# A change to a kernel

A Trainium2 kernel in Tile. Each change is traced through the code before it is run; then its result is given, and at the end why.

## The inputs

From the reference program:

~~~python
D_MODEL = 2048
BATCH = 1
SEQ = 256
DEPTH = 1
MEM_LEN = 256
DA_HEADS = 4
DA_HEAD_DIM = 128
DA_V_DIM = 2 * DA_HEAD_DIM
RET_HEADS = 4
RET_QK_DIM = 128
RET_V_DIM = 256
MIX_WIDTH = DA_HEADS * DA_V_DIM + RET_HEADS * RET_V_DIM
COL_SIZES = (
    DA_HEADS * 2 * DA_HEAD_DIM,
    DA_HEADS * 2 * DA_HEAD_DIM,
    DA_HEADS * DA_V_DIM,
    RET_HEADS * RET_QK_DIM,
    RET_HEADS * RET_QK_DIM,
    RET_HEADS * RET_V_DIM,
    RET_HEADS * RET_V_DIM,
)
IN_COLS = sum(COL_SIZES)
XATTN_HEADS = 4
XATTN_HEAD_DIM = D_MODEL // XATTN_HEADS
D_FF = ((8 * D_MODEL + 3 * 256 - 1) // (3 * 256)) * 256
BLOCK = 128
CHUNK = 128
NORM_EPS = 1e-6
NEG_INF = -1e30
D_MIX = D_MODEL
GM_WIDTH = D_MIX // 2
LRU_WIDTH = D_MIX - GM_WIDTH
GM_HEADS = 8
GM_HEAD_DIM = GM_WIDTH // GM_HEADS
LRU_HEADS = 8
LRU_BLOCK = LRU_WIDTH // LRU_HEADS
LRU_CONV = 4
LRU_C = 8.0
FFN_MULT = 3
D_FF_2 = FFN_MULT * D_MODEL
FFN_CONV = 3
IN_COLS_2 = 2 * GM_WIDTH + 2 * LRU_WIDTH
RMS_EPS = 1e-6
def setup_inputs(seed=0):
    out = dict(first_inputs(seed))
    for name, value in second_inputs(seed + 1).items():
        if name != "x":
            out[name + "_2"] = value
    return out
def setup_inputs(seed=0):
    import zlib
    import numpy as np
    out = dict(_drawn_inputs(seed))
    spreads = {}
    factors = {'lambda_q1': 5.186,
     'da_subln_g': 4.008,
     'norm_x_g': 8.0,
     'norm_mem_g': 8.0,
     'norm_ffn_g': 3.709,
     'gm_v_g_2': 3.795,
     'gm_v_b_2': 21.742,
     'lru_ba_2': 26.86,
     'lru_bx_2': 8.0,
     'ffn_conv_b_2': 4.709}
    for name, (base, spread) in spreads.items():
        noise = np.random.default_rng([zlib.crc32(name.encode()), seed]).standard_normal(out[name].shape)
        drawn = base * np.exp(spread * noise) if base else spread * noise
        out[name] = __import__('jax').numpy.asarray(drawn.astype(out[name].dtype))
    for name, factor in factors.items():
        out[name] = (out[name] * factor).astype(out[name].dtype)
    return out
~~~

## The kernel

This version passes the check below.

~~~python
import math
from contextlib import ExitStack, nullcontext
import concourse.bass as bass
import concourse.tile as tile
from concourse import mybir
from concourse._compat import with_exitstack
F32 = mybir.dt.float32
F32R = mybir.dt.float32r
I32 = mybir.dt.int32
AF = mybir.ActivationFunctionType
ALU = mybir.AluOpType
AX = mybir.AxisListType
PSUM = bass.MemoryType.PSUM
P = 128
S = 256
D = 2048
KT = D // P
EPS = 1e-6
LN_EPS = 1e-5
LOOKAHEAD = 4
PARTS = [(0, 4), (4, 8), (8, 11)]
KINDS = "NSNSNSNN"
PARTS2 = [(0, 4), (4, 8), (8, 12)]
KINDS2 = "NNSNNSNN"
KINDS_DOWN = "NNNSNSNN"
TAIL = 5
_COLS = [
    ("norm_mix_g", 16), ("norm_x_g", 16), ("norm_mem_g", 16), ("norm_ffn_g", 16),
    ("norm_f_g", 16), ("norm1_g_2", 16), ("norm2_g_2", 16), ("final_g_2", 16),
    ("da_subln_g", 2), ("lru_conv_w_2", 32), ("lru_conv_b_2", 8), ("lru_ba_2", 8),
    ("lru_bx_2", 8), ("lru_lambda_2", 8), ("gm_out_g_2", 8), ("lru_out_g_2", 8),
    ("ffn_conv_w_2", 288), ("ffn_conv_b_2", 96),
    ("gm_bs_2", 8),
    ("lambda_q1", 1), ("lambda_q2", 1), ("lambda_k1", 1), ("lambda_k2", 1),
]
_OFF = {}
_n = 0
for _name, _w in _COLS:
    _OFF[_name] = _n
    _n += _w
NPAR = _n
@with_exitstack
def tile_kernel(ctx, tc, x, xT, mem, memT, par, alibi, rdecay, ident_d, bc_rows, gm_wsT,
                lru_wa, lru_wx, w_in_f, w_in_t, w_o, w_xq, w_xk, w_xv, w_xo, w_gu, w_down,
                w_in2_f, w_in2_t, w_out2, w_uv, w_down2, w_down2_t, out):
    nc = tc.nc
    V, A, T, G = nc.vector, nc.scalar, nc.tensor, nc.gpsimd
    cpool = ctx.enter_context(tc.tile_pool(name="cpool", bufs=1))
    wraw = ctx.enter_context(tc.tile_pool(name="wraw", bufs=3))
    wsum = ctx.enter_context(tc.tile_pool(name="wsum", bufs=2))
    whi = ctx.enter_context(tc.tile_pool(name="whi", bufs=5))
    wlo = ctx.enter_context(tc.tile_pool(name="wlo", bufs=5))
    tpool = ctx.enter_context(tc.tile_pool(name="tpool", bufs=54))
    spool = ctx.enter_context(tc.tile_pool(name="spool", bufs=8))
    psg = ctx.enter_context(tc.tile_pool(name="psg", bufs=4, space=PSUM))
    pss = ctx.enter_context(tc.tile_pool(name="pss", bufs=4, space=PSUM))
    cnt = [0]
    def nm(s):
        cnt[0] += 1
        return f"{s}_{cnt[0]}"
    def ft():
        return tpool.tile([P, 2, S], F32, tag="t", name=nm("f"))
    def rt():
        return tpool.tile([P, 2, S], F32R, tag="t", name=nm("r"))
    def flat(f):
        return f.rearrange("p a b -> p (a b)")
    class Pair:
        def __init__(self, joined):
            self.t = [rt(), rt()]
            self.joined = joined
        def hi(self, k):
            return self.t[k][:, 0, :] if self.joined else self.t[0][:, k, :]
        def lo(self, k):
            return self.t[k][:, 1, :] if self.joined else self.t[1][:, k, :]
        def both(self, k):
            return flat(self.t[k])
        def blk(self, k, t):
            return self.hi(k)[:, t * P:(t + 1) * P], self.lo(k)[:, t * P:(t + 1) * P]
        def fill(self, src, gcols=None):
            if gcols is None and not self.joined:
                split(self.t[0], self.t[1], src)
            else:
                for k in range(2):
                    split(self.hi(k), self.lo(k), src[:, k, :], None if gcols is None else gcols[k])
            return self
    class Quad:
        def __init__(self, kind, src, gcols=None, psum=True):
            f = ft() if psum else src
            if gcols is not None:
                for k in range(2):
                    A.activation(f[:, k, :], src[:, k, :], AF.Identity, scale=gcols[k])
            elif psum:
                A.copy(f, src)
            self.raw = [rt(), rt()]
            split(self.raw[0], self.raw[1], f)
            A1, A2 = f[:, :, 0:P], f[:, :, P:]
            e = ft()
            if kind == "D":
                x = rt()
                V.tensor_tensor(e[:, :, 0:P], A1, A2, ALU.subtract)
                split(x[:, :, 0:P], x[:, :, P:], e[:, :, 0:P])
                self.x = [x[:, :, 0:P], x[:, :, P:]]
            else:
                b = e.rearrange("p a (b n) -> p (a b) n", b=2)
                V.tensor_tensor(b[:, 0, :], A2[:, 0, :], A2[:, 1, :], ALU.add)
                V.tensor_tensor(b[:, 2, :], A2[:, 0, :], A1[:, 0, :], ALU.subtract)
                V.tensor_tensor(b[:, 1, :], A1[:, 0, :], b[:, 0, :], ALU.subtract)
                V.tensor_tensor(b[:, 3, :], A1[:, 1, :], b[:, 1, :], ALU.add)
                x = [rt(), rt()]
                split(x[0], x[1], e)
                self.x = [t.rearrange("p a (b n) -> p (a b) n", b=2) for t in x]
        def blk(self, k, t):
            return [r[:, k, t * P:(t + 1) * P] for r in self.raw]
        def diff(self, k):
            return [r[:, k, :] for r in self.x]
        def sums(self, i):
            return [r[:, i, :] for r in self.x]
    def st(n=2):
        return spool.tile([P, 8], F32, tag="s", name=nm("s"), bufs=32)[:, :n]
    def gps():
        return psg.tile([P, 512], F32, tag="g", name=nm("pg"))
    def sps():
        return pss.tile([P, 512], F32, tag="p", name=nm("pp"))
    pr = cpool.tile([P, NPAR], F32, name="pr")
    xt = cpool.tile([P, 2, D], F32, name="xt")
    ident = cpool.tile([P, P], F32, name="ident")
    ones = cpool.tile([P, P], F32, name="ones")
    nc.sync.dma_start(out=pr[:, 0:16], in_=par[:, 0:16])
    mhalf = cpool.tile([P, 2], F32, name="mhalf")
    V.memset(ones, 1.0)
    V.memset(mhalf, -0.5)
    A.activation(st(1), mhalf[:, 0:1], AF.Square)
    def col(name, i=0):
        o = _OFF[name] + i
        return pr[:, o:o + 1]
    def cols(name, i, n):
        o = _OFF[name] + i
        return pr[:, o:o + n]
    def split(hi, lo, src, gcol=None):
        if gcol is None:
            A.copy(hi, src)
            V.tensor_tensor(lo, src, hi.bitcast(F32), ALU.subtract)
        else:
            A.activation(hi, src, AF.Identity, scale=gcol)
            V.scalar_tensor_tensor(lo, src, gcol, hi.bitcast(F32), ALU.mult, ALU.subtract)
    def xpose_split(src, c, gcols=None, joined=False, quad=None):
        pt = sps().rearrange("p (k s) -> p k s", k=2)
        for k in range(2):
            for t in range(2):
                T.transpose(pt[:, k, t * P:(t + 1) * P], src[t][:, c + k * P:c + (k + 1) * P], ident)
        if quad is not None:
            return Quad(quad, pt, gcols)
        return Pair(joined).fill(pt, gcols)
    def mm3(out, lh, rh, start, stop):
        T.matmul(out, lhsT=lh[0], rhs=rh[0], start=start, stop=False)
        T.matmul(out, lhsT=lh[0], rhs=rh[1], start=False, stop=False)
        T.matmul(out, lhsT=lh[1], rhs=rh[0], start=False, stop=stop)
    def rsqrt(v, n):
        y = st(n)
        G.tensor_tensor(y, v, mhalf[:, :n], ALU.pow)
        return y
    class Sq:
        def __init__(self, pieces):
            self.n = pieces
            self.acc = spool.tile([P, 2, 8], F32, tag="sq", name=nm("sq"), bufs=8)[:, :, :pieces]
        def add(self, t, i, ap):
            junk = spool.tile([P, 512], F32, tag="junk", name=nm("junk"), bufs=1)[:, :ap.shape[-1]]
            A.activation(junk, ap, AF.Square, accum_out=self.acc[:, t, i:i + 1])
        def mean(self, n):
            v = st()
            V.tensor_reduce(v, self.acc, AX.X, ALU.add)
            return v
        def rstd(self, n, eps=EPS):
            v = self.mean(n)
            V.tensor_scalar(v, v, 1.0 / n, eps, ALU.mult, ALU.add)
            return rsqrt(v, 2)
    def rows(c):
        d = flat(ft())[:, 0:S]
        for t in range(2):
            V.tensor_scalar(d[:, t * P:(t + 1) * P], ident, c[:, t:t + 1], None, ALU.mult)
        ps = sps()
        T.matmul(ps[:, 0:S], lhsT=ones, rhs=d, start=True, stop=True)
        r = spool.tile([P, S], F32, tag="rows", name=nm("rows"), bufs=3)
        A.copy(r, ps[:, 0:S])
        return r
    def bc2(r):
        return r.unsqueeze(1).to_broadcast([P, 2, S])
    seq = [(w_in_f, 0, u) for u in range(2)]
    for i in range(2):
        seq += [(w_in_f, g, u) for g in (2 * i, 2 * i + 1, 4 + 2 * i, 5 + 2 * i) for u in range(2)
                if g > 0]
        seq += [(w_in_t, i, u) for u in range(4)]
    seq += [(w_in_f, g, u) for g in range(8, 12) for u in range(2)]
    seq += [(w_in_t, g, u) for g in range(2, 6) for u in range(4)]
    seq += [(w_o, g, u) for g in range(4) for u in range(4)]
    seq += [(w_xk, g, u) for g in range(8) for u in range(2)]
    seq += [(w_xv, g, u) for g in range(4) for u in range(4)]
    seq += [(w_xq, g, u) for g in range(8) for u in range(2)]
    seq += [(w_xo, g, u) for g in range(4) for u in range(4)]
    for g0, g1 in PARTS:
        seq += [(w_gu, g, u) for g in range(g0, g1) for u in range(8)]
        seq += [(w_down, g, u) for g in range(2) for u in range(2 * g0, 2 * g1)]
    seq += [(w_in2_t, 2 + g, u) for g in range(2) for u in range(4)]
    seq += [(w_in2_f, 4 + g, u) for g in range(4) for u in range(2)]
    seq += [(w_in2_f, g, u) for g in range(4) for u in range(2)]
    seq += [(w_in2_t, g, u) for g in range(2) for u in range(4)]
    seq += [(w_out2, g, u) for g in range(4) for u in range(4)]
    for g0, g1 in PARTS2:
        seq += [(w_uv, g, u) for g in range(g0, g1) for u in range(8)]
        seq += [(w_down2, g, u) for g in range(2) for u in range(2 * g0, 2 * g1)] if g0 < PARTS2[-1][0] else []
    g0, g1 = PARTS2[-1]
    seq += [(w_down2, 0, u) for u in range(2 * g0, 2 * g1)]
    seq += [(w_down2_t, g, u) for g in range(2) for u in range(g1 - g0)]
    feed = []
    pos = [0, 0]
    def kind(w, u):
        if w is w_down or w is w_down2:
            return KINDS_DOWN[u % 8] if u < 2 * (PARTS if w is w_down else PARTS2)[-1][0] else "N"
        return KINDS[u] if w is w_gu else KINDS2[u] if w is w_uv else "N"
    pieces = [(w, g, u, i) for w, g, u in seq for i in ((0, 1) if kind(w, u) == "N" else "acbd")]
    raws, last, sums, behind = [], [None], {}, [None]
    def fetch():
        w, g, u = seq[pos[0]]
        raw = wraw.tile([P, 2048], F32, tag="w", name=nm("w"))
        n = 2 if pos[0] == 0 else 1
        for i in range(n):
            c = slice(2048 // n * i, 2048 // n * (i + 1))
            last[0] = nc.sync.dma_start(out=raw[:, c], in_=w[g, u][:, c])
        raws.append(raw)
        pos[0] += 1
    def push():
        w, g, u, i = pieces[pos[1]]
        if not raws:
            fetch()
        raw = raws[0]
        if i in (1, "d"):
            raws.pop(0)
        pos[1] += 1
        if pos[1] > len(pieces) - TAIL:
            hi, lo = [flat(rt()) for _ in range(2)], [flat(rt()) for _ in range(2)]
            for k in range(2):
                split(hi[k], lo[k], raw[:, 1024 * i + 512 * k:1024 * i + 512 * k + 512])
        else:
            if i == "c":
                hi, lo = flat(rt()), flat(rt())
            else:
                hi = whi.tile([P, 1024], F32R, tag="h", name=nm("wh"))
                lo = wlo.tile([P, 1024], F32R, tag="l", name=nm("wl"))
            b = raw.rearrange("p (b n) -> p b n", n=512)
            if i == "a":
                sums["b"] = wsum.tile([P, 2, 512], F32, tag="t", name=nm("wt"))
                with tc.issue_after(behind[0]) if behind[0] is not None else nullcontext():
                    V.tensor_tensor(sums["b"], b[:, 3:4, :].to_broadcast([P, 2, 512]), b[:, 0:3:2, :],
                                    ALU.subtract)
            if i == "c":
                d = sums["d"] = wsum.tile([P, 2, 512], F32, tag="t", name=nm("wt"))
                V.tensor_tensor(d[:, 0, :], sums["b"][:, 0, :], b[:, 2, :], ALU.subtract)
                V.tensor_tensor(d[:, 1, :], d[:, 0, :], b[:, 1, :], ALU.add)
            if i in ("b", "d"):
                src = sums.pop(i).rearrange("p b n -> p (b n)")
            else:
                src = raw[:, {0: slice(0, 1024), 1: slice(1024, 2048), "a": slice(0, 1024),
                              "c": slice(1024, 1536)}[i]]
            split(hi, lo, src)
        feed.append((w, g, u, i, hi, lo))
    def half(w, g, u, i, n):
        while pos[1] < len(pieces) and len(feed) < 1 + LOOKAHEAD:
            push()
        w_, g_, u_, i_, hi, lo = feed.pop(0)
        assert w_ is w and (g_, u_, i_) == (g, u, i)
        if isinstance(hi, list):
            return hi, lo
        return [[t[:, k * n:(k + 1) * n] for k in range(t.shape[-1] // n)] for t in (hi, lo)]
    bg = []
    def tick():
        for g in list(bg):
            try:
                next(g)
            except StopIteration:
                bg.remove(g)
    def spawn(gen, delay=0):
        def late():
            for _ in range(delay):
                yield
            yield from gen
        bg.append(late())
    def need(lst, i):
        while lst[i] is None:
            assert bg
            tick()
        return lst[i]
    def gemm_fm(wap, g, acts):
        ps = [gps(), gps()]
        nu = len(acts) // 4
        for u in range(nu):
            for h in range(2):
                hi, lo = half(wap, g, u, h, 256)
                ops = [need(acts, 4 * u + 2 * h + k // 2) for k in range(4)]
                begin, end = u == 0 and h == 0, u == nu - 1 and h == 1
                def full(m, k, stop):
                    T.matmul(ps[m], lhsT=hi[k][:, m * P:(m + 1) * P], rhs=ops[k].both(k % 2),
                             start=begin and k == 0, stop=stop, skip_group_check=True)
                def low(m, k):
                    T.matmul(ps[m][:, S:], lhsT=lo[k][:, m * P:(m + 1) * P], rhs=ops[k].hi(k % 2),
                             start=False, stop=False, skip_group_check=True)
                for m in range(2):
                    wide_first = begin or (m == 0 and not end)
                    if wide_first:
                        for k in range(4):
                            full(m, k, False)
                    for k in range(4):
                        low(m, k)
                    if not wide_first:
                        for k in range(4):
                            full(m, k, end and k == 3)
                tick()
        return ps
    def gemm_tm(wap, g, acts, k0=0, ps=None, tail=0):
        if ps is None:
            ps = [gps(), gps()]
        nu = len(acts) // 2
        later = []
        for u in range(nu):
            for h in range(2):
                hi, lo = half(wap, g, k0 + u, h, 512)
                a = need(acts, 2 * u + h)
                def part(t, u=u, h=h, hi=hi, lo=lo, a=a):
                    tsl = slice(t * P, (t + 1) * P)
                    for k in range(2):
                        mm3(ps[t], (a.hi(k)[:, tsl], a.lo(k)[:, tsl]), (hi[k], lo[k]),
                            u == 0 and h == 0 and k == 0, u == nu - 1 and h == 1 and k == 1)
                part(0)
                if 2 * u + h < 2 * nu - tail:
                    part(1)
                else:
                    later.append(part)
                tick()
        if tail:
            return lambda: [f(1) for f in later]
        return ps
    def gemm_q(wap, g, acts, sums_done):
        M = [None] * 8
        n = len(acts)
        ks = [kind(wap, u) for u in range(n)]
        total = {m: sum(1 if k == "S" else 2 if m in (2, 3, 4, 5) else 0 for k in ks) for m in range(1, 8)}
        done = [0] * 8
        def prod(m, a, b):
            if M[m] is None:
                M[m] = gps() if m in (2, 3, 4, 5) else sps()
            done[m] += 1
            mm3(M[m], a, b, done[m] == 1, done[m] == total[m])
        for u in range(n):
            a = need(acts, u)
            if ks[u] == "N":
                plan = [(0, [(2, 0, 0, 0), (2, 0, 1, 1), (4, 1, 0, 0), (4, 1, 1, 1)]),
                        (1, [(5, 1, 1, 0), (5, 1, 0, 1), (3, "D", 1, 0), (3, "D", 0, 1)])]
                for i, ops in plan:
                    hi, lo = half(wap, g, u, i, 512)
                    for m, t, k, b in ops:
                        prod(m, a.diff(k) if t == "D" else a.blk(k, t), (hi[b], lo[b]))
                    tick()
            else:
                plan = [("a", [(1, a.blk(0, 0), 0), (2, a.blk(1, 0), 1)]),
                        ("c", [(3, a.sums(3), 0)]),
                        ("b", [(5, a.sums(0), 0), (7, a.sums(2), 1)]),
                        ("d", [(6, a.sums(1), 0), (4, a.blk(1, 1), 1)])]
                for i, ops in plan:
                    hi, lo = half(wap, g, u, i, 512)
                    for m, x, b in ops:
                        prod(m, x, (hi[b], lo[b]))
                    if i in "cd":
                        tick()
                if "S" not in ks[u + 1:]:
                    sums_done(M)
        return M
    def gemm_sum(wap, g, acts, k0, sums_done):
        M = {}
        n = len(acts)
        ks = [kind(wap, k0 + u) for u in range(n)]
        first, end = ks.index("S") if "S" in ks else n, n - ks[::-1].index("S") if "S" in ks else 0
        ns, nn = ks.count("S"), ks.count("N")
        total = {11: 2 * nn + ns, 12: 2 * nn + ns, 21: 2 * nn + ns, 22: 2 * nn, 1: ns, 5: ns, 6: ns, 7: ns}
        done = dict.fromkeys(total, 0)
        def prod(m, a, b):
            if m not in M:
                M[m] = gps() if m > 10 else sps()
            done[m] += 1
            mm3(M[m], a, b, done[m] == 1, done[m] == total[m])
        for u in range(n):
            if u == first:
                for v in range(first, end):
                    need(acts, v)
            a = need(acts, u)
            if ks[u] == "N":
                plan = [(0, [(11, a.blk(0, 0), 0), (11, a.blk(1, 0), 1), (21, a.blk(0, 1), 0), (21, a.blk(1, 1), 1)]),
                        (1, [(22, a.blk(1, 1), 0), (22, a.blk(0, 1), 1), (12, a.blk(1, 0), 0), (12, a.blk(0, 0), 1)])]
            else:
                plan = [("a", [(1, a.blk(0, 0), 0), (11, a.blk(1, 0), 1)]),
                        ("c", [(12, a.sums(3), 0)]),
                        ("b", [(5, a.sums(0), 0), (7, a.sums(2), 1)]),
                        ("d", [(6, a.sums(1), 0), (21, a.blk(1, 1), 1)])]
            for i, ops in plan:
                hi, lo = half(wap, g, k0 + u, i, 512)
                for m, x, b in ops:
                    prod(m, x, (hi[b], lo[b]))
                if not first <= u < end:
                    tick()
            if u == end - 1:
                sums_done(M)
        return M
    def quad_group(wap, g, acts):
        m, u2, u3 = flat(ft()), flat(ft()), flat(ft())
        def early(M):
            A.copy(m, M[1])
            V.tensor_tensor(u2, M[6], m, ALU.add)
            V.tensor_tensor(u3, M[7], u2, ALU.add)
        M = gemm_q(wap, g, acts, early)
        s = [flat(ft()), flat(ft())]
        def finish(then):
            V.tensor_tensor(s[0], M[2], m, ALU.add)
            then(0)
            behind[0] = V.tensor_tensor(s[1], M[4], u3, ALU.add).ins
            then(1)
            V.tensor_tensor(u2, M[5], u2, ALU.add)
            V.tensor_tensor(u3, M[5], u3, ALU.add)
            V.tensor_tensor(u2, M[3], u2, ALU.add)
            return [u2, u3]
        return s, finish
    def evac_fm(ps, r):
        f = ft()
        for m in range(2):
            A.copy(f[:, m, :], ps[m][:, S:])
            V.tensor_tensor(f[:, m, :], ps[m][:, 0:S], f[:, m, :], ALU.add)
        V.tensor_tensor(f, f, bc2(need(r, 0)), ALU.mult)
        return f
    def evac_tm(ps, c, func=AF.Identity):
        res = []
        for t in range(2):
            f = flat(ft())
            A.activation(f, ps[t], func, scale=need(c, 0)[:, t:t + 1])
            res.append(f)
        return res
    def evac_split(ps, c):
        res = []
        for t in range(2):
            hi, lo = flat(rt()), flat(rt())
            split(hi, lo, ps[t], need(c, 0)[:, t:t + 1])
            res.append((hi, lo))
        return res
    def xs(t, g):
        return xt[:, t, 512 * g:512 * g + 512]
    xrow = [xt[:, 0, :], xt[:, 1, :]]
    def add_x(ps, g):
        for t in range(2):
            V.tensor_tensor(xs(t, g), xs(t, g), ps[t], ALU.add)
    def add_quads(wap, g, acts, k0):
        def early(M):
            m, u2, u3, v = (flat(ft()) for _ in range(4))
            A.copy(m, M[1])
            V.tensor_tensor(u2, M[6], m, ALU.add)
            V.tensor_tensor(u3, M[7], u2, ALU.add)
            V.tensor_tensor(u2, M[5], u2, ALU.add)
            V.tensor_tensor(v, M[5], u3, ALU.add)
            for x, f in zip(parts, (m, u3, v, u2)):
                V.tensor_tensor(x, x, f, ALU.add)
        parts = [xs(0, 2 * g), xs(1, 2 * g), xs(1, 2 * g + 1), xs(0, 2 * g + 1)]
        M = gemm_sum(wap, g, acts, k0, early)
        for x, i in zip(parts, (11, 21, 22, 12)):
            V.tensor_tensor(x, x, M[i], ALU.add)
    def operands(g, acts, gcols, kinds=None):
        for p in range(2):
            c = 4 * g + 2 * p
            acts[2 * g + p] = xpose_split(xrow, P * c, [gcols[:, c + j:c + j + 1] for j in range(2)], True,
                                          None if kinds is None else kinds[2 * g + p].replace("N", "D"))
            yield
    def next_in(g, acts, sq, gcols, after=None, kinds=None):
        if acts is not None:
            for _ in operands(g, acts, gcols, kinds):
                pass
        for t in range(2):
            sq.add(t, g, xs(t, g))
        if after is not None:
            after(g)
        yield
    def stats(sq, rc, rr=None):
        rc[0] = sq.rstd(D)
        if rr is not None:
            yield
            rr[0] = rows(rc[0])
        yield
    def load(src, p):
        f = ft()
        nc.sync.dma_start(out=f, in_=src[:, 2 * p:2 * p + 2, :])
        return f
    def load_split(f, gname, p, sq):
        a = Pair(True).fill(f, [col(gname, 2 * p + j) for j in range(2)])
        if sq is not None:
            square(f, sq)
        return a
    def square(f, sq):
        s = ft()
        A.activation(s, f, AF.Square)
        sq.append(s)
    def sum_squares(sq, eng):
        while len(sq) > 1:
            eng.tensor_tensor(sq[0], sq[0], sq.pop(1), ALU.add)
    def col_stats(sq, n):
        tot = sps()
        for t in range(2):
            for j in range(2):
                T.matmul(tot[:, t:t + 1], lhsT=sq[:, j, t * P:(t + 1) * P],
                         rhs=ones[:, 0:1], start=(j == 0), stop=(j == 1))
        v = st()
        V.tensor_scalar(v, tot[:, 0:2], 1.0 / n, EPS, ALU.mult, ALU.add)
        return rsqrt(v, 2)
    fs, h_a, sq1 = [], [None] * 8, []
    def x_gen():
        n = m = 0
        for step in "LWLLSWLLS,SWLLS,SLSQQ,SSQQQQQQ":
            if step == "L":
                fs.append(load(xT, len(fs)))
            elif step == "W":
                fetch()
            elif step == "S":
                h_a[n] = load_split(fs[n], "norm_mix_g", n, None)
                n += 1
            elif step == "Q":
                square(fs[m], sq1)
                sum_squares(sq1, V)
                m += 1
            else:
                yield
    spawn(x_gen())
    tick()
    nc.sync.dma_start(out=ident, in_=ident_d)
    nc.sync.dma_start(out=pr[:, 16:], in_=par[:, 16:])
    def big(src):
        a = [ft(), ft()]
        for i in range(2):
            nc.sync.dma_start(out=a[i], in_=src[:, 2 * i:2 * i + 2, :])
        return a
    ps_q = gemm_fm(w_in_f, 0, h_a)
    al = big(alibi)
    rs1c = [col_stats(sq1[0], D)]
    rs1 = [rows(rs1c[0])]
    lam_init = 0.8 - 0.6 * math.exp(-0.3 * 0)
    neglam = cpool.tile([P, 1], F32, name="neglam")
    gda = cpool.tile([P, 2], F32, name="gda")
    def lambda_gen():
        lp = st()
        V.tensor_tensor(lp, cols("lambda_q1", 0, 2), cols("lambda_k1", 0, 2), ALU.mult)
        V.tensor_scalar(gda, cols("da_subln_g", 0, 2), 1.0 - lam_init, None, ALU.mult)
        yield
        lps = sps()
        T.matmul(lps[:, 0:2], lhsT=ones, rhs=lp, start=True, stop=True)
        le = st()
        A.activation(le, lps[:, 0:2], AF.Exp)
        yield
        V.scalar_tensor_tensor(neglam, le[:, 0:1], -1.0, le[:, 1:2], ALU.mult, ALU.add)
        V.tensor_scalar(neglam, neglam, -lam_init, None, ALU.add)
        yield
    def av_stage(pT, v, off):
        po = sps().rearrange("p (t e) -> p t e", t=2)
        es = slice(off, off + 256)
        mm3(po[:, 0, :], parts(pT, slice(0, P)), parts(v[0], es), True, True)
        mm3(po[:, 1, :], parts(pT, slice(P, 2 * P)), parts(v[0], es), True, False)
        mm3(po[:, 1, :], parts(pT, slice(2 * P, 3 * P)), parts(v[1], es), False, True)
        sq = Sq(1)
        for t in range(2):
            sq.add(t, 0, po[:, t, :])
        vv = st()
        V.tensor_scalar(vv, sq.acc[:, :, 0], 1.0 / 256, EPS, ALU.mult, ALU.add)
        rr = rsqrt(vv, 2)
        o = ft()
        for t in range(2):
            A.activation(o[:, t, :], po[:, t, :], AF.Identity, scale=rr[:, t:t + 1])
        return o
    def parts(pair, sl):
        return [w[:, sl] for w in pair]
    def split_new(src):
        hi, lo = (flat(rt())[:, :src.shape[-1]] for _ in range(2))
        split(hi, lo, src)
        return hi, lo
    mixed = [None] * 8
    def diff_head(h, q, k, v):
        scs, sms = [], []
        for qt in range(2):
            nk = P * (qt + 1)
            ps = sps()[:, 0:2 * nk].rearrange("p (c k) -> p c k", c=2)
            for c in range(2):
                mm3(ps[:, c, :], parts((q.hi(c), q.lo(c)), slice(qt * P, (qt + 1) * P)),
                    parts((k.hi(c), k.lo(c)), slice(0, nk)), True, True)
            sc = ft()[:, :, 0:nk]
            V.scalar_tensor_tensor(sc, ps, P ** -0.5,
                                   al[h // 2][:, h % 2, S - nk:S].unsqueeze(1).to_broadcast([P, 2, nk]),
                                   ALU.mult, ALU.add)
            mx = st()
            V.tensor_reduce(mx, sc, AX.X, ALU.max, negate=True)
            sm = st()
            for c in range(2):
                A.activation(sc[:, c, :], sc[:, c, :], AF.Exp, bias=mx[:, c:c + 1],
                             accum_out=sm[:, c:c + 1])
            scs.append(sc)
            sms.append(sm)
            yield
        for sc, sm in zip(scs, sms):
            rc = st()
            V.reciprocal(rc, sm)
            V.tensor_tensor(rc[:, 1:2], rc[:, 1:2], neglam, ALU.mult)
            V.tensor_scalar(sc[:, 0, :], sc[:, 0, :], rc[:, 0:1], None, ALU.mult)
            V.scalar_tensor_tensor(sc[:, 0, :], sc[:, 1, :], rc[:, 1:2], sc[:, 0, :],
                                   ALU.mult, ALU.add)
        yield
        pT_ps = sps()
        for qt in range(2):
            for kt in range(qt + 1):
                T.transpose(pT_ps[:, (qt + kt) * P:(qt + kt + 1) * P],
                            scs[qt][:, 0, kt * P:(kt + 1) * P], ident)
        pT = split_new(pT_ps[:, 0:3 * P])
        yield
        o = av_stage(pT, v, (h % 2) * 256)
        yield
        yield
        yield
        mixed[h] = xpose_split([o[:, 0, :], o[:, 1, :]], 0, [gda[:, 0:1], gda[:, 1:2]])
        yield
    spawn(lambda_gen())
    for i in range(2):
        q, k = [None] * 2, [None] * 2
        for j in range(2):
            q[j] = Pair(False).fill(evac_fm(ps_q if i + j == 0 else gemm_fm(w_in_f, 2 * i + j, h_a), rs1))
        for j in range(2):
            k[j] = Pair(False).fill(evac_fm(gemm_fm(w_in_f, 4 + 2 * i + j, h_a), rs1))
        v = evac_split(gemm_tm(w_in_t, i, h_a), rs1c)
        for j in range(2):
            spawn(diff_head(2 * i + j, q[j], k[j], v), 3 * j)
    rp, ro = [None] * 4, [None] * 4
    def ret_scores(h, q, k):
        ps = sps()
        mm3(ps[:, 0:S], parts(k, slice(0, P)), q, True, True)
        mm3(ps[:, S:S + P], parts(k, slice(P, S)), parts(q, slice(P, S)), True, True)
        f = flat(ft())[:, 0:3 * P]
        V.tensor_tensor(f[:, 0:S], ps[:, 0:S], rd[h // 2][:, h % 2, :], ALU.mult)
        V.tensor_tensor(f[:, S:S + P], ps[:, S:S + P], rd[h // 2][:, h % 2, 0:P], ALU.mult)
        pT = split_new(f)
        rp[h] = pT
        yield
    def ret_av(h, v):
        ro[h] = av_stage(rp[h], v, (h % 2) * 256)
        yield
    def ret_gate(h, sr):
        for t in range(2):
            V.tensor_tensor(ro[h][:, t, :], ro[h][:, t, :], sr[t][:, 256 * (h % 2):256 * (h % 2) + 256],
                            ALU.mult)
        yield
        mixed[4 + h] = xpose_split([ro[h][:, 0, :], ro[h][:, 1, :]], 0)
        yield
    rq = [Pair(False).fill(evac_fm(gemm_fm(w_in_f, 8 + j, h_a), rs1)) for j in range(2)]
    rk = [None] * 2
    for j in range(2):
        rk[j] = Pair(False).fill(evac_fm(gemm_fm(w_in_f, 10 + j, h_a), rs1))
        if j == 0:
            rd = big(rdecay)
        for i in range(2):
            spawn(ret_scores(2 * j + i, (rq[j].hi(i), rq[j].lo(i)), (rk[j].hi(i), rk[j].lo(i))), i)
    for i in range(2):
        v = evac_split(gemm_tm(w_in_t, 2 + i, h_a), rs1c)
        for j in range(2):
            spawn(ret_av(2 * i + j, v), 2 * j)
    with tc.issue_after(last[0].ins):
        for t in range(2):
            nc.sync.dma_start(out=xt[:, t, :], in_=x[t])
    for i in range(2):
        sr = evac_tm(gemm_tm(w_in_t, 4 + i, h_a), rs1c, AF.Silu)
        for j in range(2):
            spawn(ret_gate(2 * i + j, sr), j)
    hm_a, sqm = [None] * 8, []
    rsmc, rsm = [None], [None]
    def mem_gen():
        fm = [load(memT, p) for p in range(2)]
        yield
        yield
        for p in range(KT // 2):
            hm_a[p] = load_split(fm[p], "norm_mem_g", p, sqm)
            sum_squares(sqm, G)
            if p + 2 < KT // 2:
                fm.append(load(memT, p + 2))
            yield
        yield
        yield
        rsmc[0] = col_stats(sqm[0], D)
        yield
        rsm[0] = rows(rsmc[0])
        yield
    spawn(mem_gen(), 2)
    sqx = Sq(4)
    hx_a = [None] * 8
    rsxc, rsx = [None], [None]
    for g in range(4):
        add_x(gemm_tm(w_o, g, mixed), g)
        spawn(next_in(g, None, sqx, None), 1)
    def chain(gens):
        for g in gens:
            yield from g
    xk = []
    for g in range(8):
        ps = gemm_fm(w_xk, g, hm_a)
        if g == 1:
            spawn(stats(sqx, rsxc, rsx))
        xk.append(Pair(False).fill(evac_fm(ps, rsm)))
    xv = []
    for g in range(4):
        if g == 3:
            spawn(chain([operands(i, hx_a, cols("norm_x_g", 0, 16)) for i in range(4)]))
        xv.append(evac_split(gemm_tm(w_xv, g, hm_a), rsmc))
    xo = [None] * 8
    def x_head(g, q, k, v):
        ps = sps().rearrange("p (t k) -> p t k", t=2)
        for t in range(2):
            for m in range(4):
                a, b = q[m // 2], k[m // 2]
                mm3(ps[:, t, :], parts((a.hi(m % 2), a.lo(m % 2)), slice(t * P, (t + 1) * P)),
                    (b.hi(m % 2), b.lo(m % 2)), m == 0, m == 3)
        mx = st()
        V.tensor_reduce(mx, ps, AX.X, ALU.max)
        V.tensor_scalar(mx, mx, -(512 ** -0.5), None, ALU.mult)
        sm = st()
        e = ft()
        for t in range(2):
            A.activation(e[:, t, :], ps[:, t, :], AF.Exp, bias=mx[:, t:t + 1], scale=512 ** -0.5,
                         accum_out=sm[:, t:t + 1])
        yield
        rc = st()
        V.reciprocal(rc, sm)
        for t in range(2):
            V.tensor_scalar(e[:, t, :], e[:, t, :], rc[:, t:t + 1], None, ALU.mult)
        yield
        pt = sps().rearrange("p (k q) -> p k q", k=2)
        for kt in range(2):
            for t in range(2):
                T.transpose(pt[:, kt, t * P:(t + 1) * P], e[:, t, kt * P:(kt + 1) * P], ident)
        pT = Pair(False).fill(pt)
        yield
        for mp in range(2):
            po = sps().rearrange("p (m q) -> p m q", m=2)
            for m in range(2):
                c = (2 * mp + m) * P
                for kt in range(2):
                    mm3(po[:, m, :], parts(v[kt], slice(c, c + P)), (pT.hi(kt), pT.lo(kt)),
                        kt == 0, kt == 1)
            xo[2 * g + mp] = Pair(False).fill(po)
            yield
    for g in range(4):
        xq = [Pair(False).fill(evac_fm(gemm_fm(w_xq, 2 * g + j, hx_a), rsx)) for j in range(2)]
        spawn(x_head(g, xq, xk[2 * g:2 * g + 2], xv[g]), 1)
    sqf = Sq(4)
    hf_a = [None] * 8
    rsf = [None]
    for g in range(4):
        add_x(gemm_tm(w_xo, g, xo), g)
        spawn(next_in(g, hf_a, sqf, cols("norm_ffn_g", 0, 16), None, KINDS), 1)
    gg = cpool.tile([P, 16], F32, name="gg")
    V.tensor_tensor(gg, cols("norm_f_g", 0, 16), cols("norm1_g_2", 0, 16), ALU.mult)
    sq_f, sq_1 = Sq(4), Sq(4)
    h2_a = [None] * 8
    def ffn_pairs(s, acts, i, sums):
        for p in range(2):
            strassen = sums and KINDS_DOWN[i + p] == "S"
            acts[i + p] = xpose_split(s, 256 * p, quad="S" if strassen else None)
            yield
    def second_norm(g):
        gf = flat(ft())
        nc.sync.dma_start(out=gf, in_=bc_rows[g].partition_broadcast(P))
        for t in range(2):
            V.tensor_tensor(xs(t, g), xs(t, g), gf, ALU.mult)
            sq_1.add(t, g, xs(t, g))
    for g0, g1 in PARTS:
        last_part = g1 == PARTS[-1][1]
        acts = [None] * (2 * (g1 - g0))
        for g in range(g0, g1):
            s, finish = quad_group(w_gu, g, hf_a)
            if g == 0:
                rsf[0] = sqf.rstd(D)
            r = [rsf[0][:, t:t + 1] for t in range(2)]
            for t, up in enumerate(finish(lambda t: A.activation(s[t], s[t], AF.Silu, scale=r[t]))):
                V.scalar_tensor_tensor(s[t], up, r[t], s[t], ALU.mult, ALU.mult)
            spawn(ffn_pairs(s, acts, 2 * (g - g0), not last_part))
        for g in range(2):
            add_quads(w_down, g, acts, 2 * g0)
            if last_part:
                for i in range(2):
                    spawn(next_in(2 * g + i, h2_a, sq_f, gg, second_norm), 1 + 2 * i)
    def tok(ins):
        tc.stamp_issue_order_token(ins.ins, "tables")
        return ins
    rfc, r1c, r1r = [None], [None], [None]
    def x_norms():
        rfc[0] = sq_f.rstd(D)
        v1 = st()
        V.tensor_tensor(v1, rfc[0], rfc[0], ALU.mult)
        V.tensor_tensor(v1, v1, sq_1.mean(D), ALU.mult)
        V.tensor_scalar(v1, v1, 1.0 / D, EPS, ALU.mult, ALU.add)
        r = rsqrt(v1, 2)
        V.tensor_tensor(r, r, rfc[0], ALU.mult)
        r1c[0] = r
        yield
        r1r[0] = rows(r)
        yield
        for t in range(2):
            V.tensor_scalar(xt[:, t, :], xt[:, t, :], rfc[0][:, t:t + 1], None, ALU.mult)
            yield
    c8 = cpool.tile([P, 2, 8], F32, name="c8")
    def softplus():
        lam = cols("lru_lambda_2", 0, 8)
        nl, ea, s_, q_, pz = st(8), st(8), st(8), st(8), st(8)
        V.tensor_scalar(nl, lam, -1.0, None, ALU.mult)
        V.tensor_tensor(ea, lam, nl, ALU.min)
        A.activation(ea, ea, AF.Exp)
        V.tensor_scalar(s_, ea, 2.0, None, ALU.add)
        V.reciprocal(s_, s_)
        V.tensor_tensor(s_, s_, ea, ALU.mult)
        V.tensor_tensor(q_, s_, s_, ALU.mult)
        V.memset(pz, 1.0 / 19)
        for n in range(17, 0, -2):
            V.tensor_tensor(pz, pz, q_, ALU.mult)
            V.tensor_scalar(pz, pz, 1.0 / n, None, ALU.add)
        V.scalar_tensor_tensor(pz, pz, 2.0, s_, ALU.mult, ALU.mult)
        V.tensor_scalar(nl, nl, 0.0, None, ALU.max)
        V.tensor_tensor(pz, pz, nl, ALU.add)
        V.tensor_scalar(c8[:, 0, :], pz, 8.0, None, ALU.mult)
        V.tensor_scalar(c8[:, 1, :], pz, -8.0, None, ALU.mult)
        yield
    vg = [[None, None], [None, None]]
    s1 = [st(), st()]
    gvg, gvb = [], []
    def v_norm(t):
        nmu = st(1)
        V.tensor_scalar(nmu, s1[t][:, 0:1], s1[t][:, 1:2], -1.0 / 1024, ALU.add, ALU.mult)
        s2 = st()
        for g in range(2):
            V.tensor_scalar(vg[t][g], vg[t][g], nmu, None, ALU.add)
            junk = spool.tile([P, 512], F32, tag="junk", name=nm("junk"), bufs=1)
            A.activation(junk, vg[t][g], AF.Square, accum_out=s2[:, g:g + 1])
        yield
        vv = st(1)
        V.tensor_tensor(vv, s2[:, 0:1], s2[:, 1:2], ALU.add)
        V.tensor_scalar(vv, vv, 1.0 / 1024, LN_EPS, ALU.mult, ALU.add)
        rr = rsqrt(vv, 1)
        yield
        for g in range(2):
            V.scalar_tensor_tensor(vg[t][g], vg[t][g], rr, gvg[g], ALU.mult, ALU.mult)
            V.tensor_tensor(vg[t][g], vg[t][g], gvb[g], ALU.add)
            yield
        for g in range(2):
            ps = sps()
            for h in range(4):
                hs = slice(h * P, (h + 1) * P)
                T.matmul(ps[:, hs], lhsT=ws[g][:, hs], rhs=vg[t][g][:, hs], start=True, stop=True)
            for h in range(4):
                hs = slice(h * P, (h + 1) * P)
                V.tensor_scalar(vg[t][g][:, hs], ps[:, hs], col("gm_bs_2", 4 * g + h), None, ALU.add)
            yield
    ws = [flat(f) for f in big(gm_wsT)]
    for f in ws:
        f3 = f.rearrange("p (h t) -> p h t", t=P)
        G.affine_select(out=f3, in_=f3, pattern=[[0, 4], [1, P]], compare_op=ALU.is_ge, fill=0.0,
                        base=0, channel_multiplier=-1)
    spawn(softplus())
    for g in range(2):
        ps = gemm_tm(w_in2_t, 2 + g, h2_a)
        if g == 0:
            spawn(x_norms())
            tick()
        for t in range(2):
            f = flat(ft())
            tok(A.activation(f, ps[t], AF.Gelu_apprx_tanh, scale=r1c[0][:, t:t + 1],
                             accum_out=s1[t][:, g:g + 1]))
            vg[t][g] = f
    for g in range(2):
        for o, lst in ((8, gvg), (10, gvb)):
            f = flat(ft())
            nc.sync.dma_start(out=f, in_=bc_rows[o + g].partition_broadcast(P))
            lst.append(f)
    for t in range(2):
        spawn(v_norm(t), 2 * t)
    wa, wx = big(lru_wa), big(lru_wx)
    rl, il, hl = [None] * 4, [None] * 4, [None] * 4
    def lru_in(p, z):
        y = ft()
        for j in range(2):
            c = 2 * p + j
            A.activation(y[:, j, :], z[:, j, :], AF.Identity, scale=col("lru_conv_w_2", 24 + c),
                         bias=col("lru_conv_b_2", c))
            for d in range(1, 4):
                V.scalar_tensor_tensor(y[:, j, d:], z[:, j, :S - d],
                                       col("lru_conv_w_2", 8 * (3 - d) + c), y[:, j, d:],
                                       ALU.mult, ALU.add)
        yield
        yield
        r_, i_ = ft(), ft()
        for j in range(2):
            h = 2 * p + j
            hs = slice((h % 4) * P, (h % 4 + 1) * P)
            ps = sps()
            T.matmul(ps[:, 0:S], lhsT=flat(wa[h // 4])[:, hs], rhs=y[:, j, :], start=True, stop=True)
            T.matmul(ps[:, S:2 * S], lhsT=flat(wx[h // 4])[:, hs], rhs=y[:, j, :], start=True, stop=True)
            tok(A.activation(r_[:, j, :], ps[:, 0:S], AF.Sigmoid, bias=col("lru_ba_2", h)))
            tok(A.activation(i_[:, j, :], ps[:, S:2 * S], AF.Sigmoid, bias=col("lru_bx_2", h)))
        yield
        V.tensor_tensor(i_, i_, y, ALU.mult)
        rl[p] = r_
        il[p] = i_
        yield
    def lru_scan():
        for p in range(4):
            t_ = ft()
            for j in range(2):
                h = 2 * p + j
                tok(A.activation(t_[:, j, :], need(rl, p)[:, j, :], AF.Tanh, scale=c8[:, 0, h:h + 1]))
                tok(A.activation(rl[p][:, j, :], rl[p][:, j, :], AF.Exp, scale=c8[:, 1, h:h + 1]))
            yield
            d_ = ft()
            V.tensor_tensor(d_, rl[p], rl[p], ALU.mult)
            V.scalar_tensor_tensor(t_, d_, 1.0, t_, ALU.add, ALU.mult)
            hl[p] = t_
            yield
        for p in range(4):
            tok(A.activation(hl[p], hl[p], AF.Sqrt))
        yield
        for p in range(4):
            V.tensor_tensor(il[p], il[p], hl[p], ALU.mult)
            for j in range(2):
                V.tensor_tensor_scan(hl[p][:, j, :], rl[p][:, j, :], il[p][:, j, :], 0.0, ALU.mult, ALU.add)
            yield
    for p in range(4):
        z = evac_fm(gemm_fm(w_in2_f, 4 + p, h2_a), r1r)
        spawn(lru_in(p, z))
    y_a = [None] * 8
    gl = []
    def lru_out():
        yield from lru_scan()
        while len(gl) < 4:
            yield
        acc = ft()
        for p in range(4):
            V.tensor_tensor(hl[p], hl[p], gl[p], ALU.mult)
            if p == 0:
                A.activation(acc, hl[p], AF.Square)
            else:
                A.activation(gl[p], hl[p], AF.Square)
                V.tensor_tensor(acc, acc, gl[p], ALU.add)
            yield
        yl = col_stats(acc, 1024)
        yield
        yr = rows(yl)
        yield
        for p in range(4):
            V.tensor_tensor(hl[p], hl[p], bc2(yr), ALU.mult)
            y_a[p] = Pair(False).fill(hl[p], [col("lru_out_g_2", 2 * p + j) for j in range(2)])
            yield
    spawn(lru_out(), 6)
    zs = []
    for p in range(4):
        zs.append(evac_fm(gemm_fm(w_in2_f, p, h2_a), r1r))
    for u in zs:
        tok(A.activation(u, u, AF.Gelu_apprx_tanh))
        gl.append(u)
    sqg = Sq(2)
    yg = [[None, None], [None, None]]
    def mix_gen(g, u):
        for t in range(2):
            V.tensor_tensor(u[t], u[t], vg[t][g], ALU.mult)
            sqg.add(t, g, u[t])
            yg[g][t] = u[t]
        if g == 1:
            rgc = sqg.rstd(1024)
            yield
            for g_ in range(2):
                for t in range(2):
                    V.tensor_scalar(yg[g_][t], yg[g_][t], rgc[:, t:t + 1], None, ALU.mult)
                for p in range(2):
                    y_a[4 + 2 * g_ + p] = xpose_split(
                        yg[g_], 256 * p, [col("gm_out_g_2", 4 * g_ + 2 * p + j) for j in range(2)])
        yield
    for g in range(2):
        ps = gemm_tm(w_in2_t, g, h2_a)
        u = []
        for t in range(2):
            f = flat(ft())
            tok(A.activation(f, ps[t], AF.Gelu_apprx_tanh, scale=r1c[0][:, t:t + 1]))
            u.append(f)
        spawn(mix_gen(g, u))
        tick()
    sq3 = Sq(4)
    h3_a = [None] * 8
    r3c = [None]
    for g in range(4):
        add_x(gemm_tm(w_out2, g, y_a), g)
        spawn(next_in(g, h3_a, sq3, cols("norm2_g_2", 0, 16), None, KINDS2), 1)
    def conv3(z, c0):
        y = ft()
        for j in range(2):
            c = c0 + j
            A.activation(y[:, j, :], z[:, j, :], AF.Identity, scale=col("ffn_conv_w_2", 192 + c),
                         bias=col("ffn_conv_b_2", c))
            for d in range(1, 3):
                V.scalar_tensor_tensor(y[:, j, d:], z[:, j, :S - d], col("ffn_conv_w_2", 96 * (2 - d) + c),
                                       y[:, j, d:], ALU.mult, ALU.add)
        return y
    def conv_pairs(gate, val, g, acts, i, pause, sums):
        for p in range(2):
            y = []
            for z, c0 in ((gate, 4 * g + 2 * p), (val, 48 + 4 * g + 2 * p)):
                pt = sps().rearrange("p (k s) -> p k s", k=2)
                for k in range(2):
                    for t in range(2):
                        T.transpose(pt[:, k, t * P:(t + 1) * P], z[t][:, (2 * p + k) * P:(2 * p + k + 1) * P],
                                    ident)
                y.append(conv3(pt, c0))
                for _ in range(pause):
                    yield
            A.activation(y[0], y[0], AF.Gelu_apprx_tanh)
            V.tensor_tensor(y[0], y[0], y[1], ALU.mult)
            if sums and KINDS_DOWN[i + p] == "S":
                acts[i + p] = Quad("S", y[0], psum=False)
            else:
                acts[i + p] = Pair(False).fill(y[0])
    sq_o = Sq(4)
    for g0, g1 in PARTS2:
        acts = [None] * (2 * (g1 - g0))
        for g in range(g0, g1):
            gate, finish = quad_group(w_uv, g, h3_a)
            if g == 0:
                r3c[0] = sq3.rstd(D)
            def scaled(t, f=gate):
                A.activation(f[t], f[t], AF.Identity, scale=r3c[0][:, t:t + 1])
            val = finish(scaled)
            for t in range(2):
                scaled(t, val)
            spawn(conv_pairs(gate, val, g, acts, 2 * (g - g0), 1 if g == g1 - 1 else 2, g1 < PARTS2[-1][1]))
        if g1 < PARTS2[-1][1]:
            for g in range(2):
                add_quads(w_down2, g, acts, 2 * g0)
    gf = []
    for g in range(4):
        f = flat(ft())
        nc.sync.dma_start(out=f, in_=bc_rows[4 + g].partition_broadcast(P))
        gf.append(f)
    add_quads(w_down2, 0, acts, 2 * PARTS2[-1][0])
    for g in range(3):
        if g == 2:
            add_x(gemm_tm(w_down2_t, 0, acts), 2)
        for t in range(2):
            sq_o.add(t, g, xs(t, g))
            V.tensor_tensor(xs(t, g), xs(t, g), gf[g], ALU.mult)
    ps = [sps(), sps()]
    second = gemm_tm(w_down2_t, 1, acts, 0, ps, TAIL)
    for t in range(2):
        if t == 1:
            second()
        V.tensor_tensor(xs(t, 3), xs(t, 3), ps[t], ALU.add)
        sq_o.add(t, 3, xs(t, 3))
        rc = st(1)
        V.tensor_reduce(rc, sq_o.acc[:, t, :], AX.X, ALU.add)
        V.tensor_scalar(rc, rc, 1.0 / D, EPS, ALU.mult, ALU.add)
        rc = rsqrt(rc, 1)
        for g in range(4):
            if g == 3:
                V.scalar_tensor_tensor(xs(t, g), xs(t, g), rc, gf[g], ALU.mult, ALU.mult)
            elif g == 1:
                V.tensor_scalar(xs(t, g), xs(t, g), rc, None, ALU.mult)
            else:
                A.activation(xs(t, g), xs(t, g), AF.Identity, scale=rc)
            nc.sync.dma_start(out=out[t][:, 512 * g:512 * g + 512], in_=xs(t, g))
def _shape_constants():
    import numpy as np
    p = np.arange(P, dtype=np.float64)[:, None]
    al = np.zeros((P, 4, S), np.float32)
    rd = np.zeros((P, 4, S), np.float32)
    j = np.arange(S, dtype=np.float64)[None, :]
    for h in range(4):
        slope = 2.0 ** (-8.0 * (h + 1) / 4)
        dist = P + p - j
        al[:, h, :] = np.where(dist >= 0, -slope * dist, -1e30)
        lg = float(np.float32(np.log(1.0 - 2.0 ** (-5.0 - h))))
        rd[:, h, :] = np.where(j >= p, np.exp(lg * np.maximum(j - p, 0)) * 128 ** -0.5, 0.0)
    return al, rd, np.eye(P, dtype=np.float32)
def kernel(**inputs):
    import numpy as np
    import concourse.bacc as _bacc
    from concourse.bass_utils import run_bass_kernel_spmd as _run
    inp = {k: np.asarray(v) for k, v in inputs.items()}
    def fmaj(a):
        return np.ascontiguousarray(a.T.reshape(-1, P, a.shape[0]).transpose(1, 0, 2))
    def wtile(w, n):
        K, N = w.shape
        kts = 2048 // n
        b = w.reshape(K // (P * kts), kts, P, N // n, n).transpose(3, 0, 2, 1, 4)
        return np.ascontiguousarray(b).reshape(N // n, K // (P * kts), P, 2048)
    def wquad(a, b):
        def blocks(w):
            return w.reshape(-1, 2, P, w.shape[1] // 512, 512).transpose(3, 0, 2, 1, 4)
        a, b = blocks(a), blocks(b)
        q = np.concatenate([a, b[:, :, :, ::-1]], axis=3)
        return np.ascontiguousarray(q).reshape(q.shape[0], q.shape[1], P, 2048)
    def pairs(w):
        w = w.reshape(w.shape[0], -1, 2, 512)
        return [w[:, :, i].reshape(w.shape[0], -1) for i in range(2)]
    par = np.concatenate(
        [inp[n].reshape(-1, P).T.reshape(P, w) for n, w in _COLS], axis=1)
    al, rd, eye = _shape_constants()
    w1 = inp["w_in"][0]
    w2 = inp["w_in_2"][0]
    arrays = {
        "x": inp["x"].reshape(2, P, D),
        "xT": fmaj(inp["x"][0]),
        "mem": inp["mem"].reshape(2, P, D),
        "memT": fmaj(inp["mem"][0]),
        "par": np.ascontiguousarray(par),
        "alibi": al,
        "rdecay": rd,
        "ident": eye,
        "bc_rows": np.concatenate([inp[n].reshape(-1, 512) for n in
                                   ("norm_f_g", "final_g_2", "gm_v_g_2", "gm_v_b_2")], axis=0),
        "gm_wsT": np.ascontiguousarray(inp["gm_ws_2"][0].transpose(2, 0, 1)).reshape(P, 4, S),
        "lru_wa": np.ascontiguousarray(inp["lru_wa_2"][0].transpose(1, 0, 2)).reshape(P, 4, S),
        "lru_wx": np.ascontiguousarray(inp["lru_wx_2"][0].transpose(1, 0, 2)).reshape(P, 4, S),
        "w_in_f": wtile(np.concatenate([w1[:, 0:2048], w1[:, 3072:4096]], axis=1), 256),
        "w_in_t": wtile(np.concatenate([w1[:, 2048:3072], w1[:, 4096:6144]], axis=1), 512),
        "w_o": wtile(inp["w_o"][0], 512),
        "w_xq": wtile(inp["w_xq"][0], 256),
        "w_xk": wtile(inp["w_xk"][0], 256),
        "w_xv": wtile(inp["w_xv"][0], 512),
        "w_xo": wtile(inp["w_xo"][0], 512),
        "w_gu": wquad(inp["w_gate"][0], inp["w_up"][0]),
        "w_down": wquad(*pairs(inp["w_down"][0])),
        "w_in2_f": wtile(w2[:, 2048:4096], 256),
        "w_in2_t": wtile(w2[:, 0:2048], 512),
        "w_out2": wtile(np.concatenate([inp["w_out_2"][0][1024:], inp["w_out_2"][0][:1024]], axis=0), 512),
        "w_uv": wquad(inp["ffn_w_up_2"][0][:, 0:6144], inp["ffn_w_up_2"][0][:, 6144:]),
        "w_down2": wquad(*pairs(inp["ffn_w_down_2"][0])),
        "w_down2_t": wtile(inp["ffn_w_down_2"][0][512 * PARTS2[-1][0]:, 1024:], 512),
    }
    nc = _bacc.Bacc("TRN2", target_bir_lowering=False, num_devices=1)
    feed, args = {}, []
    for n, a in arrays.items():
        feed[f"in_{n}_dram"] = a
        args.append(nc.dram_tensor(f"in_{n}_dram", a.shape, mybir.dt.from_np(a.dtype), kind="ExternalInput").ap())
    args.append(nc.dram_tensor("out_0_dram", (2, P, D), F32, kind="ExternalOutput").ap())
    with tile.TileContext(nc, schedule_with_timeline_sim=True) as tc:
        tile_kernel(tc, *args)
    r = _run(nc, [feed], core_ids=[0])
    return np.asarray(r.results[0]["out_0_dram"]).reshape(1, S, D)
~~~

## The check

Each version is built for the chip and then run in the instruction-level simulator with its race detector on. The run must end, and the outputs must be finite and agree with the reference within bounds. A version can fail by a data race, a semaphore race, a deadlock, NaN or inf, wrong values, a read of memory that it has not written, or a refusal by the build. The simulator fills memory that was never written with NaN and refuses most reads of bytes that still belong to an earlier tile. Tile gives a tile its slot at its first write; tiles of one tag take their slots in the order in which the code first writes them, while other ready work may be reordered; a deadlock over slots is found when the kernel is built.

## Change 1, to the kernel above

~~~diff
--- before.py
+++ after.py
@@ -50,7 +50,7 @@
     wsum = ctx.enter_context(tc.tile_pool(name="wsum", bufs=2))
     whi = ctx.enter_context(tc.tile_pool(name="whi", bufs=5))
     wlo = ctx.enter_context(tc.tile_pool(name="wlo", bufs=5))
-    tpool = ctx.enter_context(tc.tile_pool(name="tpool", bufs=54))
+    tpool = ctx.enter_context(tc.tile_pool(name="tpool", bufs=52))
     spool = ctx.enter_context(tc.tile_pool(name="spool", bufs=8))
     psg = ctx.enter_context(tc.tile_pool(name="psg", bufs=4, space=PSUM))
     pss = ctx.enter_context(tc.tile_pool(name="pss", bufs=4, space=PSUM))
~~~

### Trace

1. The diff has one hunk. `tpool` goes from `bufs=54` to `bufs=52`. Every tile made by `ft()` and `rt()` carries `tag="t"` in that pool with shape `[P, 2, S]` of 4 bytes, so 2 KiB per partition. No shape, index, semaphore, PSUM pool or other tag is touched.

2. Does SBUF space matter? The pool shrinks by 4 KiB per partition, so space cannot become short. This closes at once.

3. Could two fewer slots let one tile overwrite another that is still read? Tile adds a release per tile that depends on all its accessors, and a new tile takes a slot only after a release. Sharing therefore becomes waiting, not corruption. The live question is whether some first write needs a 53rd slot while the other 52 tiles cannot be released until after it.

4. Early phase, differential heads. `h_a` holds 8 `Pair`s, so 16 tiles; `al` holds 2. One trip of `i` has q at 4, k at 4 and v at 4 (two token tiles, hi and lo). That is 30, plus score tiles, `pT`, `o` and the first `mixed` pairs. `fs` and `sq1` drain before the heads. The sum stays in the forties at most, so attention moves to phases where whole operand sets coexist.

5. Memory phase. `hm_a` is 8 joined pairs, 16 tiles. The `xk` loop makes `xk.append(Pair(False).fill(evac_fm(ps, rsm)))` for g = 0 to 7: 8 pairs, 16 tiles. All are kept, because `x_head` g reads `xk[2 * g:2 * g + 2]`. `xv.append(evac_split(...))` makes `hi, lo = flat(rt()), flat(rt())` for two t, so 4 tiles per g and 16 after four trips, all kept for `parts(v[kt], ...)`.

6. Where does `hx_a` enter? At `g == 3` the chain of `operands` is spawned before the last `xv` GEMM. That GEMM has nu = 4 and two halves, so 8 ticks. At tick j it has just read `hm_a[j]` for its last time, and the generator fills `hx_a[j]` with 2 tiles. `hm_a` shrinks as `hx_a` grows: 16 (`hx_a`/`hm_a`) + 16 (`xk`) + 12 (`xv`) = 44. The last `evac_split` brings it to 48. `xpose_split` there goes from PSUM straight to a `Pair`, with no extra `ft()`. This point fits in 52.

7. Next line: `xq = [Pair(False).fill(evac_fm(gemm_fm(w_xq, 2 * g + j, hx_a), rsx)) for j in range(2)]`, first trip g = 0.
   For j = 0, `f = ft()` in `evac_fm` takes 49, and the pair's hi and lo take 50 and 51. After `split` ends, `f` is released, leaving 50.
   For j = 1, `f` takes 51. `A.copy(hi, src)` first-writes hi at 52. Then `V.tensor_tensor(lo, src, hi.bitcast(F32), ALU.subtract)` first-writes lo while it reads both `f` (as `src`) and hi. That requires slot 53.

8. Can any of the 52 be released before that write?
   `hx_a` (16): every later `gemm_fm(w_xq, 2..7, hx_a)` reads all 8 pairs. Running all six of those early is impossible, since each takes two `psg` banks out of 4, and their evacuations need `ft()` tiles whose first writes come later in the same tag's order.
   `xk` (16): pairs 0 and 1 are read by `x_head` 0, whose mm3 loop over m = 0..3 reads `q[m // 2]`, so it needs `q[1]` lo, the tile being written. The others belong to later heads with later q.
   `xv` (16): read in `x_head` only after the softmax, which follows those scores.
   `xq[0]` (2): read by the same scores, which are incomplete without `q[1]`.
   `f` and hi: read by the blocked instruction itself.
   None can go, so the write waits on releases that depend on it.

9. Are these 48 long-lived tiles possibly fewer? The weights come through `whi`/`wlo` here, since `kind` returns "N" for these matrices and `TAIL` applies only to the last five pieces, so they add and remove nothing. `rows` and statistics live in `spool`. The count 16 + 16 + 16 + 2 + 3 = 53 stands, and it fits the old 54.

10. Remaining places, briefly: once head 0 has its scores, `xk` and q tiles are freed, so later trips ease. The FFN phases need no count, because the build meets the cycle above on every schedule: same-tag first writes keep code order and no reordering frees a slot. Slot cycles are found when the kernel is built, and none of the other fault classes is reached. The forecast is a deadlock over the slots of tag "t" at the second `xq` pair of head 0.

Verdict before the run: it deadlocks (chance of passing: 4 in 100).

### Result

The version deadlocked.

~~~text
DeadlockException: Deadlock detected!
Tile r_941_4992 (needed by I-5086, InstTensorTensor from kernel.py::142) is waiting for a slot of tag 't' of pool 'tpool' (bufs=52); all of that tag's slots are held by f_954_5079, r_684_3529, r_685_3530, r_699_3625, r_700_3626, r_719_3733, r_720_3734, r_734_3829, r_735_3830, r_749_3925, r_750_3926, r_764_4021, r_765_4022, r_779_4117, r_780_4118, r_794_4213, r_795_4214, r_819_4361, r_820_4362, r_821_4365, r_822_4366, r_845_4507, r_846_4508, r_847_4511, r_848_4512, r_871_4653, r_872_4654, r_873_4657, r_874_4658, r_881_4686, r_882_4687, r_886_4713, r_887_4714, r_892_4742, r_893_4743, r_897_4769, [cut]
Tile pg_1001_5360 (needed by I-5368, InstMatmult from kernel.py::301) is waiting for a slot of tag 'g' of pool 'psg' (bufs=4); all of that tag's slots are held by pg_957_5089, pg_958_5090, pg_980_5230, pg_981_5231.
Tile w_1037_5579 (needed by I-5580, InstDMACopy from kernel.py::228) is waiting for a slot of tag 'w' of pool 'wraw' (bufs=3); all of that tag's slots are held by w_1003_5362, w_1012_5436, w_1026_5503.
Tile wh_1006_5384 (needed by I-5386, InstTensorCopy from kernel.py::141) is waiting for a slot of tag 'h' of pool 'whi' (bufs=5); all of that tag's slots are held by wh_1004_5364, wh_983_5234, wh_988_5271, wh_994_5310, wh_996_5330.
If the tiles on a line above must be live at the same time, raise bufs= for their tag or give some of them another tag.
  line 1150, in kernel: with tile.TileContext(nc, schedule_with_timeline_sim=True) as tc:
~~~

## Trying a fix

Steps 7 and 8 found it: `r_941` is the lo of the second `xq` pair, `f_954` the value from `evac_fm`, and `bufs=52` one short of 53. The list is cut. The repair moves that short-lived value into the existing `junk` slot.

~~~diff
--- before.py
+++ after.py
@@ -427,6 +427,9 @@
             return [u2, u3]
         return s, finish
-    def evac_fm(ps, r):
-        f = ft()
+    def evac_fm(ps, r, scratch=False):
+        if scratch:
+            f = spool.tile([P, 512], F32, tag="junk", name=nm("junk"), bufs=1).rearrange("p (a b) -> p a b", a=2)
+        else:
+            f = ft()
         for m in range(2):
             A.copy(f[:, m, :], ps[m][:, S:])
@@ -752,5 +755,5 @@
             yield
     for g in range(4):
-        xq = [Pair(False).fill(evac_fm(gemm_fm(w_xq, 2 * g + j, hx_a), rsx)) for j in range(2)]
+        xq = [Pair(False).fill(evac_fm(gemm_fm(w_xq, 2 * g + j, hx_a), rsx, True)) for j in range(2)]
         spawn(x_head(g, xq, xk[2 * g:2 * g + 2], xv[g]), 1)
     sqf = Sq(4)
~~~

The peak becomes 48 long-lived tiles plus four for `xq`, exactly 52, and the scores then free eight. `rsx` is already set, so nothing else takes `junk` before the split ends, and no space is added. The risk is a second tight place: the first FFN's `add_quads` reaches 27 + 20 + 4 = 51, the second's 50. The other phases, counted roughly, stay lower. Chance of passing: 87 in 100.

The patched version passed the check.

The run confirms that the build now finds slots at `bufs=52` and that the values hold in the simulator; the patched version was not run on a chip. The patch cures the fault and keeps the whole change. It gives up an overlap: successive `xq` evacuations, and the squares in `Sq.add`, now share the one `junk` slot, so each waits for the previous use. The pass does not prove the counts of 52, 51 and 50.

## Why change 1 failed

The deciding rule is stated with the check: a tile takes its slot at its first write, and tiles of one tag are first written in code order. A write that needs a new slot therefore deadlocks when every holder is needed by that write or by work behind it. The kernel before the change has the same lines and was protected only by its two extra slots.

On a chip. The build stops while the instructions are being ordered, so no program exists and nothing reaches a chip.

The trace in hindsight. The forecast was right. Steps 7 and 8 decided it.

Step 9 is false in part: "`rows` and statistics live in `spool`". `rows` also builds `d = flat(ft())[:, 0:S]`, and `square` takes `s = ft()`, both of tag "t". They are short-lived and finished before this point, so the count of 53 stands.

Step 4's "stays in the forties at most" was a guess: the overlap of the two head trips was not counted. The patched version passes at `bufs=52`, so that phase fits in 52 slots, but the run does not test the smaller number.

To carry over. When a Tile pool's `bufs` is lowered, count the tiles of the shared tag live at the tightest first write, including the temporary source and the `hi` tile that a `split` still reads, and check whether any holder can be released before that write.
